# A change to a kernel

A Trainium2 kernel in raw Bass. Each change is traced through the code before it is run; then its result is given, and at the end why.

## The inputs

From the reference program:

~~~python
D_MODEL = 1024
BATCH = 1
SEQ = 512
DEPTH = 2
DEC_BATCH = 8
DEC_SEQ = 8
PAST_LEN = 2048
PAGE_SIZE = 128
HEAD_DIM = 64
MIX_WIDTH = D_MODEL
NSA_HEADS = 8
NSA_KV_HEADS = 2
NSA_GROUP = NSA_HEADS // NSA_KV_HEADS
NSA_WIDTH = NSA_HEADS * HEAD_DIM
KV_W = NSA_KV_HEADS * HEAD_DIM
CONV_CH = MIX_WIDTH - NSA_WIDTH
N_BRANCH = 3
CMP_BLOCK = 32
CMP_STRIDE = 16
CMP_HIDDEN = 128
SEL_BLOCK = 64
N_SELECT = 16
WINDOW = 512
CONV_WIDTH = 31
D_FF = 2816
FFN_CONV_WIDTH = 3
ROPE_THETA = 10000.0
EPS = 1e-6
Q_BLOCK = 128
GATE_COLS = NSA_HEADS * N_BRANCH
IN_COLS = NSA_WIDTH + 6 * KV_W + GATE_COLS + 2 * CONV_CH
kernel_name = "hymba_nsa_conformer_convffn_step"
~~~

The reference program's inputs, by name, type and shape:

~~~text
x_prompt: float32 [1, 512, 1024]
x_sample: float32 [8, 8, 1024]
cache_k_cmp: float32 [2, 160, 128, 2, 64]
cache_v_cmp: float32 [2, 160, 128, 2, 64]
cache_k_slc: float32 [2, 160, 128, 2, 64]
cache_v_slc: float32 [2, 160, 128, 2, 64]
state_k_win: float32 [2, 8, 512, 2, 64]
state_v_win: float32 [2, 8, 512, 2, 64]
state_conv: float32 [2, 8, 30, 512]
state_ffn_conv: float32 [2, 8, 2, 2816]
page_table: int32 [8, 16]
attn_norm: float32 [2, 1024]
w_in: float32 [2, 1024, 2328]
q_norm: float32 [2, 64]
k_norm: float32 [2, 3, 64]
kc_norm: float32 [2, 64]
cmp_pos: float32 [2, 32, 64]
cmp_w1_k: float32 [2, 2048, 128]
cmp_w2_k: float32 [2, 128, 64]
cmp_w1_v: float32 [2, 2048, 128]
cmp_w2_v: float32 [2, 128, 64]
conv_w: float32 [2, 31, 512]
conv_b: float32 [2, 512]
conv_ln_g: float32 [2, 512]
conv_ln_b: float32 [2, 512]
w_out: float32 [2, 1024, 1024]
ffn_norm: float32 [2, 1024]
w_up: float32 [2, 1024, 5632]
ffn_conv_w: float32 [2, 3, 2816]
ffn_conv_b: float32 [2, 2816]
w_down: float32 [2, 2816, 1024]
~~~

## The kernel

This version passes the check below. Parts that the changes do not touch are left out, as marked.

~~~python
from collections import defaultdict
from contextlib import ExitStack
import itertools
import concourse.bass as bass
import numpy as np
from concourse import mybir
F32 = mybir.dt.float32
BF16 = mybir.dt.bfloat16
I32 = mybir.dt.int32
U32 = mybir.dt.uint32
ALU = mybir.AluOpType
ACT = mybir.ActivationFunctionType
X = mybir.AxisListType.X
ds = bass.ds
P = 128
DM, SEQ, DEPTH, DB, DS, PAST, PAGE = 1024, 512, 2, 8, 8, 2048, 128
HD, NH, NKV, G = 64, 8, 2, 4
CC = 512
DFF = 2816
WIN, CW, FW = 512, 31, 3
NSEL, SELB = 16, 64
CH = 128
# ... lines 23 to 25 left out
NS = DB * DS
NT = SEQ + NS
HN = NT // 2
KD = DM // P
CT = CC // P
FT = DFF // P
# ... lines 32 to 35 left out
NPOOL = DB * (PAST // PAGE) * 5 // 4
NPR = DB // 2
NJOB = DB + 1
CHUNK = 16
NPAIR = CHUNK // 2
NCS = (PAST - 32) // CHUNK + 1
# ... lines 42 to 48 left out
XSEG = CW - 1 + DS
XS0 = CW - 1 + SEQ
XW = XS0 + DB * XSEG
# ... lines 52 to 58 left out
def host_tables():
    f = np.float32
    half = HD // 2
# ... lines 62 to 70 left out
    causal = np.zeros((P, SEQ), f)
# ... lines 72 to 96 left out
def host_layouts(a):
# ... lines 98 to 108 left out
    w1 = np.stack([a["cmp_w1_k"], a["cmp_w1_v"]], 1).reshape(DEPTH, 2, 16, P, CH).transpose(0, 3, 1, 2, 4)
# ... lines 110 to 121 left out
    hist = np.zeros((DEPTH, P, CT, DB, XSEG), f)
# ... lines 123 to 125 left out
    kvc = np.stack([blocks("cache_k_cmp"), blocks("cache_v_cmp")], 5).reshape(DEPTH, NPOOL, P, 256)
# ... lines 127 to 134 left out
def build(nc, I, O):
    ctx = ExitStack()
    with ctx:
# ... lines 138 to 141 left out
        XC = sb("XC", [P, CT, XW])
        WRt = sb("WR", [P, 4 * KD * P + 64])
        rA = sb("rA", [P, KD * NT])
        rB = sb("rB", [P, 2 * FT * P])
        rC = sb("rC", [P, FT * NT])
# ... lines 147 to 149 left out
        causal = sb("causal", [P, SEQ])
# ... lines 151 to 155 left out
        YB = sb("YB", [P, SEQ])
# ... lines 157 to 159 left out
        posb = sb("posb", [P, 2])
# ... lines 161 to 176 left out
        ps = ctx.enter_context(nc.psum_tensor("ps", [P, 8, 512], F32))
# ... lines 178 to 192 left out
        CX = [[r[:, a + n * i:a + n * (i + 1)] for i in range(2)] for r, a, n in cmp_at]
        CG = [[r[:, a + n * (2 + i):a + n * (3 + i)] for i in range(2)] for r, a, n in cmp_at]
        CX.append([KT[:, 0, 2 * NCS * i:2 * NCS * (i + 1)] for i in range(2)])
        CG.append([KT[:, 1, 2 * NCS * i:2 * NCS * (i + 1)] for i in range(2)])
        LATE = ((2, 1, ((0, 4), (1, 4))), (5, 3, ((0, 7), (1, 4))), (4, 0, ((0, 4), (1, 7))),
                (7, 1, ((0, 4), (1, 4))), (6, 3, ((0, 7), (1, 4))))
        late = [(3 + i, b, n, c, bank) for i, (b, c, hs) in enumerate(LATE) for n, bank in hs]
        HALVES = [late[1:4], late[4:7], late[7:10], []]
# ... lines 201 to 209 left out
        ZW = [[WD[:, 0, 0:KD * CHW], 0], [WD[:, 1, 0:KD * CHW], 0], [rC[:, zw:zw + KD * CHW], 0],
              [rC[:, zw + KD * CHW:zw + KD * CHW * 3 // 2], catT[:, 0:3, :].rearrange("p k n -> p (k n)")[:, 0:KD * CHW // 2]]]
        kvc = [rB[:, 0:5120], WRt[:, :], rD[:, 0:4096]]
# ... lines 213 to 218 left out
        PB = [[rA[:, 512 * i:512 * (i + 1)] for i in range(4)], [Z[:, i, 0:512] for i in range(4)],
              [XC[:, i, CW - 1:XS0] for i in range(4)]]
        PT = [rA[:, 2048 + 512 * i:2560 + 512 * i].rearrange("p (k n) -> p k n", n=P) for i in range(4)]
        CS = rA[:, 2048:3072]
        CT8 = rB[:, 4096:5120].rearrange("p (k n) -> p k n", n=P)
        cst = rA[:, 4096:4192]
        S = rA[:, 0:2704]
        near = [XC[:, :, CW - 1:XS0], rC[:, 6520:6520 + 4 * WIN].rearrange("p (i n) -> p i n", i=4)]
        KwT = [[at[:, e] for e in range(2)] for at in near]
        vwin = [[at[:, 2 + e] for e in range(2)] for at in near]
        VN = [rA[0:DS, 2704 + 512 * q:3216 + 512 * q].rearrange("p (e n) -> p e n", e=2) for q in range(2)]
        osb = rA[:, 3728:3792]
        ksT = [rB[:, 2048 * e:2048 * (e + 1)] for e in range(2)]
# ... lines 232 to 237 stand in the diff
        gth = [rD[:, 2304 + 576 * i:2880 + 576 * i] for i in range(2)]
        GBf = [rD[:, 594 * i:594 * (i + 1)] for i in range(2)]
# ... lines 240 to 244 left out
        WS = [XC[:, :, CW - 1:XS0].rearrange("p s (k n) -> p s k n", k=4),
# ... lines 246 to 254 left out
        DT4 = [rA[:, FH * HN:FH * HN + 5 * HN].rearrange("p (k n) -> p k n", k=5), catf[:, FH * HN:FH * HN + 5 * HN].rearrange("p (k n) -> p k n", k=5),
# ... lines 256 to 263 left out
        names = ("x_in0 x_in1 x_in2 x_in3 const_in pages_in const_ok idx_made setup par_in hist_in w1_in uc_out "
                 "wr_in0 wr_in1 wr_in2 wr_in3 wr_in4 wr_in5 wd_in0 wd_in1 zw_in2 zw_in3 unit_made z_made z_kept down_made wa_in wb_in va_in vb_in dt_made ds_made d_added sq_made sq_added sq_summed mu_made "
                 "var_made std_made h_made glu_gate glu_done conv_made mu_taken "
# ... lines 267 to 273 stand in the diff
        def counter():
            seen_of = defaultdict(int)
            def count(name, k=1):
# ... lines 277 to 282 stand in the diff
            return (2 * f + 4) % 6, (2 * f + 5) % 6
# ... lines 284 to 289 left out
        def _(sp):
# ... lines 291 to 296 left out
            def up_ring(l, n):
# ... lines 298 to 301 left out
                sp.dma_start(flat(ring6[s]), I["w_up"][l, n]).then_inc(sh[f"wr_in{s}"], 16)
            def qkv(l, ch):
                sp.dma_start(WD[:, ch % 2, 0:KD * CHW], I["w_qkv"][l, ch]).then_inc(sh[f"wd_in{ch % 2}"], 16)
# ... lines 305 to 308 left out
            def fetch_cmp(l, b):
                at = rows_at(b)
                for g, page in enumerate(pages(b)):
                    sp.dma_start(kvc[at][:, 256 * g:256 * (g + 1)],
                                 I["kvc"][l, ds(page, 1)].rearrange("a p e -> (a p) e")).then_inc(sh[f"kv_in{at}"], 16)
            def fetch_window(l, p):
                two = slice(2 * p, 2 * p + 2)
                sp.dma_start(near[p % 2][:, 0:2], I["kwT"][l, two].rearrange("e p n -> p e n")).then_inc(sh[f"win_in{p % 2}"], 16)
                sp.dma_start(near[p % 2][:, 2:4], I["state_v_win"][l, two].rearrange("e (p j) h d -> p e (j h d)", j=4)).then_inc(sh[f"win_in{p % 2}"], 16)
# ... lines 318 to 321 left out
            def fetch_keys(l, p, es=(0, 1)):
                for e in es:
                    for g, page in enumerate(pages(2 * p + e)):
                        sp.dma_start(ksT[e][:, P * g:P * (g + 1)],
                                     I["ksT"][l, ds(page, 1)].rearrange("a p e -> (a p) e")).then_inc(sh["ks_in"], 16)
            def down(l, m, a=0, b=FT):
                sp.dma_start(DW[m // 2 % 2][:, m % 2, a:b],
                             I["w_down"][l, m].rearrange("p (f n) -> p f n", f=FT)[:, a:b]).then_inc(sh[("wa_in", "va_in", "wb_in", "vb_in")[m % 4]], 16)
            for i in range(4):
                sp.dma_start(xT[:, 2 * i:2 * i + 2, :], I["x"][:, 2 * i:2 * i + 2, :]).then_inc(sh[f"x_in{i}"], 16)
            sp.dma_start(par[:, :], I["par"][0]).then_inc(sh["par_in"], 16)
            for s in range(2):
                ring(s, I["w_glu"][0, s])
            sp.dma_start(pgs[:, :], I["page_table"].rearrange("b m -> (b m)").rearrange("(a n) -> a n", a=1)).then_inc(sh["pages_in"], 16)
            for l in range(DEPTH):
# ... lines 337 to 343 left out
                if l == 0:
                    sp.dma_start(XC[:, :, XS0:XW], I["hist"][0].rearrange("p (c n) -> p c n", c=CT)).then_inc(sh["hist_in"], 16)
# ... lines 346 to 349 left out
                sp.dma_start(rD[:, 4096:8192], I["w1"][l]).then_inc(sh["w1_in"], 16)
# ... lines 351 to 354 left out
                sp.dma_start(ZW[2][0], I["w_qkv"][l, 2]).then_inc(sh["zw_in2"], 16)
                for i in range(2):
                    sp.dma_start(ZW[3][i], I["w_qkv"][l, 3, :, i * KD * CHW // 2:(i + 1) * KD * CHW // 2]).then_inc(sh["zw_in3"], 16)
# ... lines 358 to 360 left out
                sp.wait_ge(*count("glu_done", CT))
                sp.dma_start(O["uc"][l], XC[:, :, SEQ:XW]).then_inc(sh["uc_out"], 16)
# ... lines 363 to 366 left out
                sp.wait_ge(*count("hid_made", 2))
                fetch_cmp(l, 3)
# ... lines 369 to 378 stand in the diff
                fetch_window(l, 0)
# ... lines 380 to 382 left out
                sp.wait_ge(*count("qb_made"))
                fetch_window(l, 1)
                fetch_new(l, 1)
                for p in range(NPR):
                    sp.wait_ge(*count("slc_made"))
                    if p + 2 == NPR:
                        fetch_keys(l, p + 1, (0,))
                        sp.wait_ge(*count("hid_made", 2))
                        for s in range(4):
                            ring(s, I["w_out"][l, s])
                        count("hid_made", 2)
                    elif p == 0:
                        fetch_keys(l, 1, (0,))
                        sp.wait_ge(*count("hid_made", 2))
                        fetch_cmp(l, 4)
                        sp.wait_ge(*count("hid_made", 2))
                        fetch_cmp(l, 7)
                    elif p == 1:
                        fetch_keys(l, 2, (0,))
                        sp.wait_ge(*count("hid_made", 2))
                        fetch_cmp(l, 6)
                    sp.wait_ge(*count("pv_done"))
# ... lines 405 to 410 stand in the diff
                for n in range(2 * FT):
# ... lines 412 to 420 left out
                if l + 1 < DEPTH:
                    sp.dma_start(par[:, :], I["par"][l + 1]).then_inc(sh["par_in"], 16)
# ... lines 423 to 433 left out
        def _(pool):
# ... lines 435 to 438 left out
            pool.memset(XC[:, :, 0:CW - 1], 0.0).then_inc(sh["const_ok"], 1)
# ... lines 440 to 442 left out
            pool.dma_start(pgi[:, :], I["chunk_pages"]).then_inc(sh["const_in"], 16)
            for dst, name in ((ident, "c_ident"), (rope, "c_rope"), (causal, "c_causal"), (cmpm, "c_cmpm"),
                              (seen, "c_seen"), (winm, "c_winm"), (newm, "c_newm"), (ov, "c_ov"), (sub, "c_sub"), (grp, "c_grp")):
                pool.dma_start(dst[:, :], I[name]).then_inc(sh["const_in"], 16)
# ... lines 447 to 458 left out
            def layer(l):
# ... lines 460 to 481 left out
                if l == 0:
                    for d, s in (("s_k_win", "state_k_win"), ("s_v_win", "state_v_win")):
                        pool.dma_start(O[d].rearrange("l b w h d -> (l b) (w h d)")[:, 0:(WIN - DS) * P],
                                       I[s].rearrange("l b w h d -> (l b) (w h d)")[:, DS * P:WIN * P]).then_inc(sh["bulk_out"], 16)
# ... lines 486 to 490 left out
                for p in range(NPR):
# ... lines 492 to 494 left out
                    pool.wait_ge(*count("pv_done"))
# ... lines 496 to 515 left out
        def _(pe):
            mm, tr = pe.matmul, pe.transpose
# ... lines 518 to 568 left out
            def weights(ch, k):
                w, at = (ZW[3][1], k - KD // 2) if ch == 3 and k >= KD // 2 else (ZW[ch][0], k)
# ... lines 571 to 617 left out
            def second(n, nb, out, pick, cg, fresh=True):
# ... lines 619 to 683 left out
            def hidden(l, job, b, n, at={}, js=range(16), bank=None, taken=None):
                if n == 0 and js[0] == 0:
                    pe.wait_ge(*count(f"kv_in{rows_at(b)}", 256))
                if job:
                    pe.wait_ge(sh["cmp_in"], 16 * l + (taken or 2 * job + n - 1))
                elif n == 0:
                    pe.wait_ge(*count("w1_in", 16))
                    pe.wait_ge(*count("pos_in"))
                ins = blocks_mlp(ps[:, bank or 4 + 3 * n], kvc[rows_at(b)], n, NCS if job else PAST // CHUNK + 1, js, at)
                if js[-1] == 15:
                    ins.then_inc(sh["hid_made"], 1)
# ... lines 695 to 717 left out
            def prompt(l):
                laid = [0]
                def lay(steps):
                    job, b, n, c, bank = late[0]
# ... lines 722 to 774 left out
                pe.wait_ge(sh["cmp_in"], 16 * l + 5)
# ... lines 776 to 782 left out
                pe.wait_ge(sh["cmp_in"], 16 * l + 6)
# ... lines 784 to 792 left out
            def decode(l):
# ... lines 794 to 799 left out
                pe.wait_ge(*count("qb_made"))
                for p in range(NPR):
# ... lines 802 to 804 left out
                    for n in range(2):
# ... lines 806 to 809 left out
                        for e, h, r in itertools.product(range(2), range(2), range(2)):
                            out, rows = 64 * e + 32 * h, slice(HD * r, HD * (r + 1))
# ... lines 812 to 814 left out
                    ins.then_inc(sh["slc_made"], 1)
                    pe.wait_ge(*count(f"win_in{p % 2}", 32))
                    pe.wait_ge(sh["kct_kept"], NJOB * l + 2 * p + 3)
                    for e, h, r in itertools.product(range(2), range(2), range(2)):
                        out, rows = 64 * e + 32 * h, slice(HD * r, HD * (r + 1))
                        mm(ps[out:out + 32, 6 + r, WIN // 2 * r:WIN // 2 * (r + 1)], QD[rows, 2 * p + e, 32 * h:32 * (h + 1)],
                           KwT[p % 2][e][rows, WIN // 2 * h:WIN // 2 * (h + 1)], start=True, stop=True)
                    for n in range(2):
                        for e in range(2):
                            b = 2 * p + e
                            ins = mm(ob[e][:, 7, n * DS:(n + 1) * DS], q[e], KT[:, n, SEQ + b * DS:SEQ + (b + 1) * DS], start=True, stop=True)
                    ins.then_inc(sh["win_made"], 1)
                    for e in range(2):
# ... lines 828 to 843 stand in the diff
                        pe.wait_ge(sh["w_masked"], (l + 1) * NPR)
                        half_unit(WR[:, 1], 7, 0, rhs=catT, K=KD - 1)
                    pe.wait_ge(*count("pc_ready"))
                    mm(ps[0:NCS, 5, 256:384], S[:, 2576:2576 + NCS], grp[:, :], start=True, stop=True).then_inc(sh["pct_made"], 1)
                    pe.wait_ge(*count("w_exped"))
                    turn(range(16, 20), 6).then_inc(sh["stw_made"], 1)
                    if not more:
                        pe.wait_ge(*count("conv_done"))
                        first_left(KD - 1, KD).then_inc(sh["left_made"], 1)
# ... lines 853 to 860 stand in the diff
                        pe.wait_ge(*count("stw_kept"))
# ... lines 862 to 866 left out
                        right_conv(0, 4, CT, KD)
                        pe.wait_ge(sh["x_left"], KD * l + 2)
                        right_conv(1, 7, CT, KD - 1)
# ... lines 870 to 872 left out
                    if not more:
                        pe.wait_ge(sh["x_left"], KD * l + 3)
                    turn(range(20, 23), 5 if more else 6).then_inc(sh["st_made"], 1)
                    if more:
                        pe.wait_ge(*count("stw_kept"))
# ... lines 878 to 888 stand in the diff
                        pe.wait_ge(*count("st_kept", 2))
                    else:
                        right_conv(1, 7, KD - 1, KD)
                        pe.wait_ge(sh["x_left"], KD * l + 4)
                        right_conv(2, 5, CT, CT + 1)
                        pe.wait_ge(*count("st_kept", 5))
                    pe.wait_ge(*count("vs_in", 32))
                    def weigh(col, j, rows, value, start, stop):
                        for r in range(4):
                            ins = mm(ps[32 * r:32 * (r + 1), 0, col:col + HD], PTS[j // 12][0:rows, j % 12, 32 * r:32 * (r + 1)],
                                     value(r // 2)[:, HD * (r % 2):HD * (r % 2 + 1)], start=start, stop=stop)
                        return ins
# ... lines 901 to 917 stand in the diff
                    for j in range(4):
                        weigh(HD, 16 + j, P, lambda e: vwin[p % 2][e][:, j * P:(j + 1) * P], j == 0, False)
                    weigh(HD, 21, DS, lambda e: VN[p % 2][:, e, P:2 * P], False, True)
                    weigh(2 * HD, 22, NCS, lambda e: Vc[(2 * p + e) % 4][0:NCS, :], True, True).then_inc(sh["pv_done"], 1)
                    if more:
# ... lines 923 to 929 stand in the diff
                        right_conv(2, 5, CT + 1, KD - 1)
                    pe.wait_ge(*count("o_ready"))
                    tr(ps[0:HD, 1, 0:P], osb, ident[:, :]).then_inc(sh["ot_made"], 1)
                pe.wait_ge(sh["s_kept"], (l + 1) * NPR)
            def mix(l):
                pe.wait_ge(*count("x_left", 4))
                for n, bank in enumerate((4, 7, 5)):
                    if n == 2:
                        half_unit(WR[:, 2], 5, 1, rhs=catT, k0=KD - 1, first=CT, last=CT - 1)
                    half_unit(WR[:, n], bank, 1, rhs=catT, K=CT, first=CT, last=CT - 1).then_inc(sh["unit_made"], 1)
# ... lines 940 to 956 left out
            def expand(l):
# ... lines 958 to 964 left out
                def first(f):
# ... lines 966 to 1099 left out
        def _(act):
            seen_of, count = counter()
            def copy(out, in_):
                return act.activation(out, in_, ACT.Copy)
            act.wait_ge(sh["const_ok"], 5)
            touched = iter(range(1, 8))
            def touch():
                at = next(touched)
# ... lines 1108 to 1132 left out
            def z_kept(t, m):
                for ch in range(NCH):
                    act.wait_ge(*count("z_made"))
                    at = NS * (ch % 2) if t == 4 else 0
# ... lines 1137 to 1159 left out
            def tanhed(cg, nb):
                act.wait_ge(*count("cmp_in"))
                act.activation(cg[:, 0:2 * nb], cg[:, 0:2 * nb], ACT.Tanh, scale=0.7978845608028654).then_inc(sh["cmp_th"], 1)
# ... lines 1163 to 1171 left out
            def keys_kept(nb, to):
                act.wait_ge(*count("kct_made"))
                copy(to[:, 0:nb], ps[:, 6, P:P + nb]).then_inc(sh["kct_kept"], 1)
            def compress(l):
                bias_kept(l, 0)
                act.wait_ge(sh["conv_made"], CT * l + 3)
# ... lines 1178 to 1195 left out
                copy(KcT[4][HD:P, 32:32 + NCP], ps[HD:P, 6, P:P + NCP]).then_inc(sh["kct_kept"], 1)
# ... lines 1197 to 1200 left out
                copy(Vc[0][0:NCS, :], ps[0:NCS, 5, 0:P]).then_inc(sh["vct_kept"], 1)
# ... lines 1202 to 1210 left out
            def prompt(l):
# ... lines 1212 to 1229 left out
                def out_kept(v):
                    g, t = STEPS[v]
                    act.wait_ge(*count("o_made"))
                    copy(catT[:, g, t * P:(t + 1) * P], ps[:, 5, 0:P]).then_inc(sh["o_kept"], 1)
# ... lines 1234 to 1238 left out
                for i in range(2):
                    copy(CT8[:, 4 * i:4 * i + 4, :], ps[:, (5, 7)[i], :].rearrange("p (k n) -> p k n", n=P)).then_inc(sh["ct_kept"], 1)
                for v in range(16):
# ... lines 1242 to 1246 left out
                    if v == 3:
                        tanhed(CG[0][0], NCS)
                        tanhed(CG[0][1], NCS)
                out_kept(15)
                tanhed(CG[late[0][3]][0], NCS)
            def decode(l):
                for p in range(NPR):
                    more = p + 1 < NPR
                    tanh = [CG[c][n] for job, b, n, c, bank in HALVES[p]]
                    if more:
                        act.wait_ge(sh["pages_in"], 16)
# ... lines 1258 to 1263 stand in the diff
                                          I["ksT"][l, ds(pages[g], 1)].rearrange("a p e -> (a p) e")).then_inc(sh["ks_in"], 16)
                    act.wait_ge(*count("cmp_max"))
                    sc = S[:, 2576:2576 + NCS]
                    act.activation(sc, ps[:, 5, 16:16 + NCS], ACT.Exp, bias=st[:, 1:2], scale=SCALE, accum_out=st[:, 2:3]).then_inc(sh["cmp_exp"], 1)
                    act.wait_ge(*count("w_masked"))
                    act.activation(S[:, 2056:2576], S[:, 2056:2576], ACT.Exp, bias=st[:, 15:16], scale=SCALE, accum_out=st[:, 17:18]).then_inc(sh["w_exped"], 1)
                    if p == 0:
                        act.wait_ge(*count("ln_made", 4))
                    else:
                        act.wait_ge(*count("conv_done"))
# ... lines 1274 to 1292 stand in the diff
                        copy(PTS[n // 3][:, 4 * n % 12:4 * n % 12 + 4, :], ps[:, n, :].rearrange("p (k n) -> p k n", n=P)).then_inc(sh["st_kept"], 1)
                    act.wait_ge(*count("st_made"))
                    small = 5 if more else 6
                    copy(PTS[1][0:DS, 8:10, :], ps[0:DS, small, 0:2 * P].rearrange("p (k n) -> p k n", n=P))
                    copy(PTS[1][0:NCS, 10, :], ps[0:NCS, small, 2 * P:3 * P]).then_inc(sh["st_kept"], 1)
                    if more:
# ... lines 1299 to 1304 stand in the diff
                        keys_kept(NCS, KcT[bb % 4])
                    act.wait_ge(*count("ot_made"))
                    for h in range(2):
                        hp = slice(HD * h, HD * (h + 1))
                        ins = copy(catT[hp, 0:G, SEQ + 2 * p * DS:SEQ + 2 * (p + 1) * DS].rearrange("p g (e i) -> p e g i", e=2),
# ... lines 1310 to 1315 stand in the diff
                act.wait_ge(*count("gb_zero"))
                act.wait_ge(*count("unit_made", KD))
                def kept(f):
# ... lines 1319 to 1321 left out
                    copy(UH[f % 2], ps[:, 7 * (f % 2), 0:HN]).then_inc(sh["p1_kept"], 1)
                    seg = GBf[f % 2][:, FS0:FWD].rearrange("p (b n) -> p b n", b=DB)
                    copy(seg[:, :, 0:FW - 1], FP[:, f * 20 + 4:f * 20 + 20].rearrange("p (b n) -> p b n", b=DB)).then_inc(sh["g1_ready"], 1)
# ... lines 1325 to 1327 left out
                copy(gb[:, FW - 1:FW - 1 + HN], ps[:, 4, 0:HN])
# ... lines 1329 to 1332 left out
                copy(upf[0][:, HN:NT], ps[:, 0, 0:HN]).then_inc(sh["g1_ready"], 1)
# ... lines 1334 to 1346 left out
            def squares(ready, left=None, right=None, order=(6, 7)):
                def half(k, hf):
                    cols = slice(hf * HN, (hf + 1) * HN)
                    act.activation(sq2[k % 2][:, cols], xT[:, k, cols], ACT.Square).then_inc(sh["sq_made"], 1)
# ... lines 1351 to 1396 left out
        def _(dve):
            tt, ts, stt = dve.tensor_tensor, dve.tensor_scalar, dve.scalar_tensor_tensor
            seen_of, count = counter()
            def step(ins):
                ins.then_inc(sh["dve_step"], 1)
                dve.wait_ge(*count("dve_step"))
# ... lines 1403 to 1544 left out
            def ln_centre():
                dve.wait_ge(*count("mu_made"))
                step(ts(halves(lnmu), ps[:, 2:4, 0:HN], 1.0 / CC, None, ALU.mult))
                for c in range(CT):
                    tt(catT[:, CT + c, :], catT[:, CT + c, :], lnmu, ALU.subtract).then_inc(sh["mu_taken"], 1)
            def ln_var():
                dve.wait_ge(*count("sq_summed", CT))
# ... lines 1552 to 1557 left out
            def ln_scale(c):
                y = catT[:, CT + c, :]
# ... lines 1560 to 1562 left out
            def gelu_in(n, nb, s, bank=None):
                dve.wait_ge(*count("hid_made"))
                x, g = CX[s][n][:, 0:2 * nb], CG[s][n][:, 0:2 * nb]
# ... lines 1566 to 1571 stand in the diff
                stt(g, g, 1.0, x, ALU.add, ALU.mult).then_inc(sh["cmp_g"], 1)
            def key_means(nb):
# ... lines 1574 to 1581 left out
            def cmp_max():
# ... lines 1583 to 1590 left out
                tt(cs, cs, cst[:, 0:32].unsqueeze(2).to_broadcast([P, 32, 32]), ALU.subtract).then_inc(sh["cs_max"], 1)
# ... lines 1592 to 1626 left out
            def prompt(l):
                def mask(v):
# ... lines 1629 to 1633 left out
                    for h in range(2):
                        for e in range(2):
                            ins = dve.tensor_tensor_reduce(pb[2 * h + e][:, 0:n], ps[:, 2 * e + h, 0:n], causal[:, SEQ - n:SEQ],
# ... lines 1637 to 1639 left out
                def weight(v):
# ... lines 1641 to 1646 left out
                    step(tt(r.rearrange("p (h e) -> p h e", h=2), r.rearrange("p (h e) -> p h e", h=2), gate, ALU.mult))
                    n = (t + 1) * P
# ... lines 1649 to 1654 stand in the diff
                weight(0)
                gelu_in(1, NCS, 0, 4)
# ... lines 1657 to 1669 left out
                ins.then_inc(sh["qb_made"], 1)
                for v in range(1, 16):
# ... lines 1672 to 1676 left out
                    if v == 6:
                        gelu_out(0, NCS, 0)
                        gelu_out(1, NCS, 0)
# ... lines 1680 to 1685 stand in the diff
                s = st
                sc = S[:, 2576:2576 + NCS]
                dve.wait_ge(*count("gates_in", 256))
                for p in range(NPR):
                    more = p + 1 < NPR
                    dve.wait_ge(*count("win_made"))
# ... lines 1692 to 1696 left out
                    dve.wait_ge(*count("small_made"))
                    step(dve.tensor_reduce(s[:, 0:1], ps[:, 5, 16:16 + NCS], X, ALU.max))
                    ts(s[:, 1:2], s[:, 0:1], -SCALE, None, ALU.mult).then_inc(sh["cmp_max"], 1)
                    step(dve.tensor_reduce(s[:, 13:14], s[:, 9:12], X, ALU.max))
                    ts(s[:, 15:16], s[:, 13:14], -SCALE, None, ALU.mult).then_inc(sh["w_masked"], 1)
                    dve.wait_ge(*count("cmp_exp"))
# ... lines 1703 to 1718 stand in the diff
                    dve.wait_ge(*count("imp_made"))
                    dve.tensor_copy(cand[:, 1:1 + NCAND], ps[:, 5, 384:384 + NCAND]).then_inc(sh["imp_kept"], 1)
# ... lines 1721 to 1727 left out
                    dve.wait_ge(*count("slc_made"))
# ... lines 1729 to 1732 left out
                                                       1.0, -3.0e38, ALU.add, ALU.max, s[:, 4 + n:5 + n])
                    step(ins)
# ... lines 1735 to 1747 stand in the diff
                        add_half(1, 7, 0)
                    dve.wait_ge(*count("s_exped"))
# ... lines 1750 to 1752 left out
                    if more:
# ... lines 1754 to 1760 left out
                    dve.wait_ge(*count("pv_done"))
                    step(ts(osb, ps[:, 0, 0:HD], s[:, 16:17], None, ALU.mult))
# ... lines 1763 to 1770 stand in the diff
                    count(f"wr_in{s}", 16 * (2 * CT + KD) // 4)
                for n in range(6):
# ... lines 1773 to 1802 left out
            def weight_sums(f):
# ... lines 1804 to 1812 left out
                tt(S4[f % 3], wg[:, 4:8], w[:, 1], ALU.subtract).then_inc(sh["ws_made"], 1)
            def input_sums():
# ... lines 1815 to 1817 left out
                tt(HS[:, 0], a12, a11, ALU.subtract).then_inc(sh["t_made"], 1)
                tt(HS[:, 2], a22, a12, ALU.subtract).then_inc(sh["t_made"], 1)
                dve.wait_ge(*count("t_made", 2))
                tt(HS[:, 1], a22, HS[:, 0], ALU.subtract).then_inc(sh["t_made"], 1)
                dve.wait_ge(*count("t_made"))
                tt(HS[:, 3], a21, HS[:, 1], ALU.subtract).then_inc(sh["t_made"], 1)
# ... lines 1824 to 1998 left out
def kernel(**inputs):
# ... lines 2000 to 2002 left out
    arrays, I, O = {}, {}, {}
    laid = host_layouts({n: np.asarray(a) for n, a in inputs.items()})
    laid["chunk_pages"] = np.repeat(laid["page_table"], PAGE // CHUNK, 1).T
    for name, a in list(host_tables().items()) + list(laid.items()):
        a = np.ascontiguousarray(a)
        arrays["in_" + name] = a
        I[name] = nc.dram_tensor("in_" + name, a.shape, mybir.dt.from_np(a.dtype), kind="ExternalInput").ap()
    for name, shape in OUTS:
        O[name] = nc.dram_tensor("out_" + name, shape, F32, kind="ExternalOutput").ap()
# ... lines 2012 to 2023 left out
~~~

## The check

Each version is built for the chip and then run in the instruction-level simulator with its race detector on. The run must end, and the outputs must be finite and agree with the reference within bounds. A version can fail by a data race, a semaphore race, a deadlock, NaN or inf, wrong values, a read of memory that it has not written, or a refusal by the build. The simulator fills memory that was never written with NaN and refuses most reads of bytes that still belong to an earlier tile. The race detector takes semaphore waits and drains, with what follows from them, as order. Queue order serves between TensorE's matmuls and transposes, except in the row-tile case below; on another engine it does not order a compute instruction's write after an earlier compute instruction's read, whatever the distance. It also counts as data races, when nothing orders them, two engines on one PSUM bank and 32-partition quadrant, reads included; two matmuls from different row tiles of one tiling mode into one bank and quadrant; and two Pool instructions in which different Q7 cores both read or both write the same 16 partitions, the cores being counted from each operand's start partition. A wait on an engine's compute instruction covers its earlier compute instructions. Most reads of SBUF or PSUM bytes last written under another tensor's name are refused, padding included.

## Change 1, to the kernel above

~~~diff
--- before.py
+++ after.py
@@ -232,6 +232,9 @@
         vsl = [rC[:, 2048 * e:2048 * (e + 1)] for e in range(2)]
         PTS = [rB[:, 4096:5632].rearrange("p (k n) -> p k n", k=12), rC[:, 4096:5504].rearrange("p (k n) -> p k n", k=11)]
         w1 = [rD[:, 4096 + 2048 * i:6144 + 2048 * i].rearrange("p (j m) -> p j m", j=16) for i in range(2)]
+        kept = [rC[:, 8568:8824], rA[:, 4432:4560]]
+        wab = [[XC[:, c, XS0 + P * i:XS0 + P * (i + 1)] for c in range(CT) for i in range(2)],
+               [t[:, P * i:P * (i + 1)] for t in (YB, causal) for i in range(4)]]
         sq2 = [rD[:, 576 * i:576 * (i + 1)] for i in range(2)]
         nrs = rD[:, 1152:1728]
         sqa = rD[:, 1728:2304]
@@ -267,7 +270,7 @@
                  "ln_made ln_tanh conv_done head_sq head_ms head_rs qk_done kv_out gates_out gates_in pos_in tr_made tr_kept "
                  "posb_kept kv_in0 kv_in1 kv_in2 xt_tr xt_cp hid_made cmp_in cmp_th cmp_g cmp_out kn_sq kn_ms kn_rs kn_made "
                  "kct_made kct_kept kz_made vct_kept sc_made masked exped p_ready pt_made pt_kept cs_made cs_max cs_exped cs_ready ct_made ct_kept o_made o_kept ks_in vs_in "
-                 "win_in0 win_in1 new_in0 new_in1 pv_done qb_made small_made slc_made win_made cmp_max cmp_exp pc_ready pct_made pct_kept w_exped stw_made stw_kept o_ready ot_made "
+                 "win_in0 win_in1 new_in0 new_in1 pv_done qb_made small_made slc_made win_made cmp_max hb_made hb_kept hs_made hx_made ab_made causal_in cmp_exp pc_ready pct_made pct_kept w_exped stw_made stw_kept o_ready ot_made "
                  "imp_made imp_kept w_masked s_masked s_exped st_made st_kept s_kept x_upd x_left left_made t_made ws_made p1_made p1_kept first_made u_made last_made g1_ready c_taken gb_ready gc_done "
                  "fs_saved ff_tanh act_done gb_zero ff_out y_out bulk_out dve_step").split()
         sh = {n: ctx.enter_context(nc.semaphore(n)) for n in names}
@@ -277,6 +280,10 @@
                 seen_of[name] += k
                 return sh[name], seen_of[name]
             return seen_of, count
+        def each_other(ap, at, m):
+            return bass.AP(ap.tensor, ap.offset + 2 * at, [list(ap.ap[0]), [4, m], [1, 2]])
+        def thirds(bank):
+            return [ps[:, bank, P * i:P * (i + 1)].rearrange("p (m h) -> p m h", h=2) for i in range(3)]
         def rows_at(b):
             return 0 if b == 0 else 1 if b % 2 else 2
         def up_slots(f):
@@ -369,10 +376,6 @@
                 fetch_cmp(l, 2)
                 sp.wait_ge(*count("hid_made", 2))
                 fetch_keys(l, 0)
-                sp.wait_ge(*count("conv_made", CT))
-                sp.wait_ge(*count("uc_out", 16))
-                if l + 1 < DEPTH:
-                    sp.dma_start(XC[:, :, XS0:XW], I["hist"][l + 1].rearrange("p (c n) -> p c n", c=CT)).then_inc(sh["hist_in"], 16)
                 sp.wait_ge(*count("hid_made", 2))
                 fetch_cmp(l, 5)
                 sp.wait_ge(sh["pt_made"], 48 * l + 48 - BANKS[STEPS[15][1]])
@@ -405,6 +408,10 @@
                     if p + 2 < NPR:
                         fetch_window(l, p + 2)
                         fetch_new(l, p + 2)
+                if l + 1 < DEPTH:
+                    sp.wait_ge(sh["hid_made"], 16 * (l + 1))
+                    sp.dma_start(XC[:, :, XS0:XW], I["hist"][l + 1].rearrange("p (c n) -> p c n", c=CT)).then_inc(sh["hist_in"], 16)
+                    sp.dma_start(causal[:, :], I["c_causal"]).then_inc(sh["causal_in"], 16)
                 down(l, 0)
                 for s in range(4):
                     ring(s, I["w_out"][l, 4 + s])
@@ -828,16 +835,38 @@
                         ins = mm(ob[e][:, 5, 16:16 + NCS], q[e], KcT[(2 * p + e) % 4][:, 0:NCS], start=True, stop=True)
                     ins.then_inc(sh["small_made"], 1)
                     more = p + 1 < NPR
-                    def half(i, js=range(16)):
+                    def third(i, part, js=range(NPAIR)):
                         job, b, n, c, bank = HALVES[p][i]
-                        earlier = [h for h in late if h[0] * 2 + h[2] < job * 2 + n and h[4] == bank]
-                        hidden(l, job, b, n, js=js, bank=bank, taken=2 * earlier[-1][0] + earlier[-1][2] + 1 if earlier else 6)
+                        if part == 0 and js[0] == 0:
+                            if n == 0:
+                                pe.wait_ge(*count(f"kv_in{rows_at(b)}", 256))
+                            if i == 2:
+                                pe.wait_ge(sh["hb_kept"], 9 * l + 3 * p + 1)
+                            elif p:
+                                pe.wait_ge(sh["hb_kept"], 9 * l + 3 * p - (0 if i == 0 else 1))
+                            elif i == 0:
+                                pe.wait_ge(sh["cmp_in"], 16 * l + 7)
+                        if part == 2 and js[0] == 0:
+                            pe.wait_ge(sh["hs_made"], 9 * l + 3 * p + i + 1)
+                            if p == 0:
+                                pe.wait_ge(sh["ab_made"], 2 * l + 2 - n)
+                        rows = kvc[rows_at(b)][:, 0:32 * PAST // CHUNK].rearrange("p (m q e) -> p q m e", q=2, e=32)[:, 1 if part == 1 else 0]
+                        for j in js:
+                            o = n * 16 + j * 2
+                            w = (w1[n][:, NPAIR + j, :], w1[n][:, j, :], wab[n][j])[part]
+                            ins = mm(thirds(bank)[part], w, rows[:, :, o:o + 2], start=j == 0, stop=j == NPAIR - 1)
+                        if js[-1] == NPAIR - 1 and part != 1:
+                            ins.then_inc(sh["hid_made" if part else "hb_made"], 1)
                     def first_left(k0, K):
                         return half_unit(WR[:, 0], 4, 0, rhs=catT, k0=k0, K=K)
                     def right_conv(n, bank, k0, K):
                         half_unit(WR[:, n], bank, 1, rhs=catT, k0=k0, K=K, first=CT, last=CT - 1)
+                    pe.wait_ge(*count("cmp_max"))
                     if more:
-                        half(0)
+                        third(0, 0)
+                        third(0, 1)
+                        third(1, 0)
+                        third(0, 2)
                     else:
                         first_left(5, KD - 1)
                         pe.wait_ge(*count("wr_in1", 16))
@@ -853,8 +882,14 @@
                     pe.wait_ge(*count("pct_kept"))
                     mm(ps[:, 5, 384:384 + NCAND], PcT[0:NCS, :], ov[0:NCS, :], start=True, stop=True).then_inc(sh["imp_made"], 1)
                     if more:
-                        half(1)
-                        half(2, range(9) if p < 2 else range(16))
+                        third(1, 1)
+                        third(1, 2)
+                        third(2, 0)
+                        if p < 2:
+                            third(2, 1, range(4))
+                        else:
+                            third(2, 1)
+                            third(2, 2)
                     else:
                         half_unit(WR[:, 1], 7, 0, rhs=catT, k0=KD - 1).then_inc(sh["left_made"], 1)
                         pe.wait_ge(*count("wr_in2", 16))
@@ -878,11 +913,11 @@
                         ca, cb = JOBS[p][0][1], JOBS[p][1][1]
                         keys_second(l, 2 * p + 3, NCS, sample_pick, CG[ca])
                         if p < 2:
-                            half(2, range(9, 11))
+                            third(2, 1, range(4, 8))
                         else:
                             pe.wait_ge(*count("conv_done", 3))
                             pe.wait_ge(*count("wr_in0", 16))
-                            pe.wait_ge(sh["cmp_in"], 16 * (l + 1))
+                            pe.wait_ge(sh["hb_kept"], 9 * (l + 1))
                             first_left(0, 2)
                         pe.wait_ge(*count("st_kept", 3))
                         values_second(l, 2 * p + 3, 2, CG[ca])
@@ -901,17 +936,17 @@
                     for j in range(16):
                         weigh(0, j, P, lambda e: vsl[e][:, j * P:(j + 1) * P], j == 0, False)
                         if j == 5 and p < 2:
-                            half(2, range(11, 12))
+                            third(2, 2, range(1))
                         if j == 5 and p == 2:
                             first_left(2, 3)
                         if j == 11 and more:
                             if p < 2:
-                                half(2, range(12, 14))
+                                third(2, 2, range(1, 3))
                             else:
                                 first_left(3, 4)
                             keys_T(NCS)
                             if p < 2:
-                                half(2, range(14, 15))
+                                third(2, 2, range(3, 5))
                             keys_second(l, 2 * p + 4, NCS, sample_pick, CG[cb])
                     pe.wait_ge(*count(f"new_in{p % 2}", 32))
                     weigh(0, 20, DS, lambda e: VN[p % 2][:, e, 0:P], False, True)
@@ -923,7 +958,7 @@
                         values_second(l, 2 * p + 4, 3, CG[cb])
                         keys_T(NCS)
                         if p < 2:
-                            half(2, range(15, 16))
+                            third(2, 2, range(5, 8))
                         else:
                             first_left(4, 5)
                     else:
@@ -1258,6 +1293,13 @@
                         pages = nc.values_load_multi_w_load_instructions(pgs[0:1, (2 * p + 3) * 16:(2 * p + 4) * 16],
                                                                          engines=[mybir.EngineType.Activation], min_val=0, max_val=NPOOL - 1,
                                                                          skip_runtime_bounds_check_because="page_table holds indices of pages of the pool")[1]
+                    def thirds_kept(i):
+                        act.wait_ge(sh["hid_made"], 16 * l + 8 + 3 * p + i)
+                        if 3 * p + i:
+                            act.wait_ge(sh["hx_made"], 9 * l + 3 * p + i)
+                        bank = HALVES[p][i][4]
+                        copy(kept[0], ps[:, bank, 0:2 * P])
+                        copy(kept[1], ps[:, bank, 2 * P:3 * P]).then_inc(sh["hb_kept"], 1)
                     def fetch_keys(gs):
                         for g in gs:
                             act.dma_start(ksT[1][:, P * g:P * (g + 1)],
@@ -1274,19 +1316,22 @@
                     act.activation(thl, catT[:, CT + p, :], ACT.Tanh, scale=0.5).then_inc(sh["ln_tanh"], 1)
                     act.wait_ge(*count("slc_made"))
                     if more:
-                        fetch_keys(range(8))
+                        fetch_keys(range(7))
                     act.wait_ge(*count("pct_made"))
                     copy(PcT[0:NCS, :], ps[0:NCS, 5, 256:384]).then_inc(sh["pct_kept"], 1)
                     act.wait_ge(*count("stw_made"))
                     copy(PTS[1][:, 4:8, :], ps[:, 6, :].rearrange("p (k n) -> p k n", n=P)).then_inc(sh["stw_kept"], 1)
                     if more:
-                        tanhed(tanh[0], NCS)
-                        fetch_keys(range(8, 16))
+                        thirds_kept(0)
+                        fetch_keys(range(7, 13))
                     act.wait_ge(*count("s_masked"))
                     act.activation(S[:, 0:2056], S[:, 0:2056], ACT.Exp, bias=st[:, 14:15], scale=SCALE, accum_out=st[:, 16:17]).then_inc(sh["s_exped"], 1)
                     if more:
+                        tanhed(tanh[0], NCS)
+                        thirds_kept(1)
                         tanhed(tanh[1], NCS)
                         if p == 2:
+                            thirds_kept(2)
                             tanhed(tanh[2], NCS)
                     for n in range(4):
                         act.wait_ge(*count("st_made"))
@@ -1299,6 +1344,7 @@
                         ba, bb = JOBS[p][0][0], JOBS[p][1][0]
                         keys_squared(NCS)
                         values_kept(NCS, Vc[ba % 4], 2)
+                        fetch_keys(range(13, 16))
                         keys_kept(NCS, KcT[ba % 4])
                         keys_squared(NCS)
                         values_kept(NCS, Vc[bb % 4], 3)
@@ -1310,6 +1356,7 @@
                                    ps[0:HD, 1, 0:P].rearrange("p (e h g i) -> p e h g i", e=2, h=2, g=G)[:, :, h])
                     ins.then_inc(sh["s_kept"], 1)
                     if p < 2:
+                        thirds_kept(2)
                         tanhed(tanh[2], NCS)
                 act.wait_ge(*count("conv_done"))
             def expand(l):
@@ -1566,6 +1613,31 @@
                 step(ts(x, ps[:, bank or 4 + 3 * n, 0:2 * nb], posb[:, n:n + 1], None, ALU.add))
                 step(stt(g, x, 0.044715, x, ALU.mult, ALU.mult))
                 stt(g, g, 1.0, x, ALU.add, ALU.mult).then_inc(sh["cmp_in"], 1)
+            def row_sums(b, n):
+                dve.wait_ge(*count("hb_made"))
+                rows = kvc[rows_at(b)][:, 0:32 * PAST // CHUNK].rearrange("p (m q e) -> p q m e", q=2, e=32)[:, :, :, 16 * n:16 * (n + 1)]
+                tt(rows[:, 0], rows[:, 0], rows[:, 1], ALU.add).then_inc(sh["hs_made"], 1)
+            def gelu_in_joined(n, s, bank):
+                dve.wait_ge(*count("hb_kept"))
+                count("hid_made")
+                first, second, third = [t.rearrange("p (m h) -> p m h", h=2) for t in (kept[0][:, 0:P], kept[0][:, P:2 * P], kept[1])]
+                even, odd = each_other(CX[s][n], 0, 64), each_other(CX[s][n], 1, 63)
+                step(tt(even, first, second, ALU.add))
+                stt(odd, second[:, 0:63], posb[:, n:n + 1], first[:, 1:64], ALU.add, ALU.add)
+                stt(even, third, posb[:, n:n + 1], even, ALU.add, ALU.subtract).then_inc(sh["hx_made"], 1)
+                dve.wait_ge(*count("hx_made"))
+                x, g = CX[s][n][:, 0:2 * NCS], CG[s][n][:, 0:2 * NCS]
+                step(stt(g, x, 0.044715, x, ALU.mult, ALU.mult))
+                stt(g, g, 1.0, x, ALU.add, ALU.mult).then_inc(sh["cmp_in"], 1)
+            def weight_sums_of(n):
+                if n:
+                    for t, i in ((YB, 0), (causal, 4)):
+                        ins = tt(t.rearrange("p (j m) -> p j m", j=4), w1[1][:, i:i + 4], w1[1][:, NPAIR + i:NPAIR + i + 4], ALU.add)
+                else:
+                    ins = tt(XC[:, :, XS0:XS0 + 2 * P].rearrange("p c (i m) -> p c i m", i=2),
+                             w1[0][:, 0:NPAIR].rearrange("p (c i) m -> p c i m", i=2),
+                             w1[0][:, NPAIR:2 * NPAIR].rearrange("p (c i) m -> p c i m", i=2), ALU.add)
+                ins.then_inc(sh["ab_made"], 1)
             def gelu_out(n, nb, s):
                 x, g = CX[s][n][:, 0:2 * nb], CG[s][n][:, 0:2 * nb]
                 dve.wait_ge(*count("cmp_th"))
@@ -1649,6 +1721,8 @@
                     for i in range(4):
                         ins = ts(pb[i][:, 0:n], pb[i][:, 0:n], st[:, c + 8 + i:c + 9 + i], None, ALU.mult)
                     ins.then_inc(sh["p_ready"], 1)
+                if l:
+                    dve.wait_ge(sh["causal_in"], 16 * l)
                 mask(0)
                 cmp_weight()
                 mask(1)
@@ -1680,6 +1754,9 @@
                     if v in (5, 8, 9, 12):
                         ln_scale((5, 8, 9, 12).index(v))
                 count("pt_made", sum(BANKS[t] for g, t in STEPS[13:]))
+                weight_sums_of(1)
+                dve.wait_ge(sh["uc_out"], 16 * (l + 1))
+                weight_sums_of(0)
                 dve.wait_ge(*count("kv_out", 16 * 12))
                 gelu_in(0, NCS, late[0][3], late[0][4])
             def decode(l):
@@ -1703,16 +1780,18 @@
                     step(ts(s[:, 3:4], s[:, 2:3], 1e-30, None, ALU.max))
                     step(dve.reciprocal(s[:, 3:4], s[:, 3:4]))
                     ts(sc, sc, s[:, 3:4], None, ALU.mult).then_inc(sh["pc_ready"], 1)
+                    halves_of = [(n, c, bank) for job, b, n, c, bank in HALVES[p]]
+                    rows_of = [(b, n) for job, b, n, c, bank in HALVES[p]]
+                    if more:
+                        row_sums(*rows_of[0])
                     y = catT[:, CT + p, :]
                     dve.wait_ge(*count("ln_tanh"))
                     step(ts(thl, thl, 0.5, 0.5, ALU.mult, ALU.add))
                     tt(y, y, thl, ALU.mult).then_inc(sh["conv_done"], 1)
-                    halves_of = [(n, NCS, c) for job, b, n, c, bank in HALVES[p]]
-                    banks_of = [bank for job, b, n, c, bank in HALVES[p]]
                     if p == 0:
                         gelu_out(0, NCS, late[0][3])
                     if more:
-                        gelu_in(*halves_of[0], banks_of[0])
+                        row_sums(*rows_of[1])
                     else:
                         dve.wait_ge(*count("left_made"))
                         add_half(0, 4, 0)
@@ -1735,13 +1814,15 @@
                     step(dve.tensor_reduce(s[:, 12:13], s[:, 4:9], X, ALU.max))
                     ts(s[:, 14:15], s[:, 12:13], -SCALE, None, ALU.mult).then_inc(sh["s_masked"], 1)
                     if more:
-                        gelu_out(*halves_of[0])
-                        gelu_in(*halves_of[1], banks_of[1])
+                        gelu_in_joined(*halves_of[0])
+                        row_sums(*rows_of[2])
+                        gelu_out(halves_of[0][0], NCS, halves_of[0][1])
+                        gelu_in_joined(*halves_of[1])
                         if p == 2:
-                            gelu_in(*halves_of[2], banks_of[2])
-                        gelu_out(*halves_of[1])
+                            gelu_in_joined(*halves_of[2])
+                        gelu_out(halves_of[1][0], NCS, halves_of[1][1])
                         if p == 2:
-                            gelu_out(*halves_of[2])
+                            gelu_out(halves_of[2][0], NCS, halves_of[2][1])
                         key_means(NCS)
                     else:
                         dve.wait_ge(*count("left_made"))
@@ -1763,8 +1844,8 @@
                     step(stt(osb, ps[:, 0, HD:2 * HD], s[:, 17:18], osb, ALU.mult, ALU.add))
                     stt(osb, ps[:, 0, 2 * HD:3 * HD], GR[:, p * 3:p * 3 + 1], osb, ALU.mult, ALU.add).then_inc(sh["o_ready"], 1)
                     if p < 2:
-                        gelu_in(*halves_of[2], banks_of[2])
-                        gelu_out(*halves_of[2])
+                        gelu_in_joined(*halves_of[2])
+                        gelu_out(halves_of[2][0], NCS, halves_of[2][1])
             def mix(l):
                 dve.wait_ge(*count("unit_made", 2 * CT))
                 for s in range(4):
~~~

### Trace

**Step 1. The diff, hunk by hunk.**
- Layout: `kept` = rC[8568:8824] and rA[4432:4560]; `wab` over XC[:, c, XS0:XS0+256], YB and causal.
- Names: hb_made, hb_kept, hs_made, hx_made, ab_made, causal_in, all used; hx_made and hb_made belong to the thirds.
- Helpers: `each_other`, a stepped pattern; `thirds`, three 128-column views of a bank.
- SP: the hist load moves behind decode and a causal reload joins it; the conv_made and uc_out waits go.
- PE: `half` becomes `third` (banks 4 and 7), with a new cmp_max wait.
- ACT: `thirds_kept`, and key fetches split 7/6/3.
- DVE: `row_sums`, `gelu_in_joined`, `weight_sums_of`, the causal_in wait, a new order.

**Step 2. Algebra.** NCS = 2016/16+1 = 127 and NPAIR = 8. With E_m and O_m the even and odd chunks, part 0 gives B·E, part 1 gives A·O, and part 2 gives (A+B)(E+O). Even windows need A·E_m + B·O_m, which is third − (first+second). `stt(even, third, posb, even, ADD, SUBTRACT)` forms (third+posb)−even. Odd windows need A·O_m + B·E_{m+1}, which is `second[:, 0:63]` + `first[:, 1:64]` + posb. The bias enters each once.

**Step 3. Indices.** `each_other(…,0,64)` ends at column 4·63+1 = 253; `(…,1,63)` ends at 2+4·62+1 = 251. Together they fill 0..253, exactly the 2·NCS = 254 columns. The rhs is [128,64,2] and the output [128,64,2], 128 fp32 columns; three make 384 ≤ 512. `wab[0][j]` with j = 2c+i matches `(c i)`; `wab[1]` is YB for j 0..3 and causal for 4..7, matching `i:i+4`. XC has 8·38 = 304 columns past XS0, so 256 fit. Partitions stay in dim 0.

**Step 4. Does a `start=True` spoil a neighbouring third?** By the Trainium skill's PSUM page, a first matmul clears bits over the bank but not data. Bank 4 takes (0,0) in full, (0,1) in full, then (0,2); the bank-7 group lies between. The split (2,1) runs 0..3 and 4..7 before (2,2) begins, so no group is open when another starts in its bank.

**Step 5. Bank assignment.** HALVES[0] is (job3,n1,bank4), (job4,n0,7), (job4,n1,4). HALVES[1] has banks 4,7,4, and HALVES[2] has 4,7,4. For p=0, i=0 waits cmp_in 16l+7, job 3 n=0's read of bank 4. i=2 waits hb_kept 9l+3p+1, the copy of i=0. At p=1, i=0 waits 9l+3 (all of p=0) and i=1 waits 9l+2, the bank-7 copy. These fit.

**Step 6. Bank 7 at p=0, i=1 has no wait of its own, and is issued earlier than before.** Window scores and both new-key scores were just put there for DVE. Does DVE finish first? The new `pe.wait_ge(*count("cmp_max"))` covers every DVE instruction before `ts(s[:, 1:2]…)`. The bank-7 readers are in left-out lines. The old half(1) followed imp_made with no wait on s_masked, so they had to precede pc_ready. The printed lines from small_made to pc_ready read only bank 5 and SBUF, so those readers sit before cmp_max. The wait closes it.

**Step 7. Bank 7 against the next trip's window matmuls.** The reader is now ACT in `thirds_kept(1)`. ACT's st_kept copies follow it, and PE waits st_kept before finishing the trip. At p=2, bank 4 is released by `hb_kept, 9*(l+1)` before `first_left(0, 2)`.

**Step 8. Row sums in place.** `row_sums` waits hb_made, so part 0 has read E. It writes only q=0 at columns 16n..16n+15, while part 1 reads q=1. The other n uses the other sixteen columns, so bytes are disjoint. Part 2 waits hs_made 9l+3p+i+1. The kv DMA reaches DVE through PE's kv_in wait. SP refills a slot after hid_made, incremented by part 2, which waited for DVE.

**Step 9. hid_made numbering.** Eight jobs give 16 per layer; job 3 n=1 is number 8, matching `16 * l + 8 + 3 * p + i`. SP's target for `fetch_cmp(l, 5)` works out at 6, then 8, 10, 12, 14 and a bare count to 16. Consistent.

**Step 10. Kept buffers.** `thirds_kept` number k waits hx_made ≥ 9l+k, except k=0 of layer 0. At k=0 of layer 1 no wait is issued, but the last read was in layer 0's decode, long covered by ACT's waits on DVE. hx_made follows both `odd` and `even` writes and the first `step`. kept[0] begins where near[1] ends (6520+2048 = 8568); kept[1] ends at 4560 < 4608. Other tenants in left-out layout lines cannot be checked.

**Step 11. Deadlock walk, p=0.** PE (0,0), (0,1), (1,0) need only cmp_max and kv_in. DVE row_sums(0) after pc_ready releases (0,2). row_sums(1) has hb_made 2 already; it releases (1,2). ACT copies i=0 after stw_kept, releasing (2,0). DVE reaches s_masked without third 2, then joined(0), then row_sums(2), whose hb_made 3 exists. ACT goes s_exped, tanh 0, copy 1, tanh 1. PE's (2,2) ends after pv_done; ACT copies it after s_kept, and p=1's (0,0) waits for that. At p=2, ACT copies 2 after tanh 1 while DVE does joined(1) then joined(2). No cycle.

**Step 12. Weight sums.** ab_made is 2l+1 after n=1 and 2l+2 after n=0; PE asks 2l+2−n. Does writing XC race with conv readers, since conv_made is not waited? DVE passed `ln_centre` and `ln_scale`, which need mu_made and so every channel's conv; uc_out 16(l+1) covers the DMA. causal's last mask read is followed by `step` waits in `weight`. w1 arrived before PE's hid_made, which DVE has waited on. YB's other users are left out.

**Step 13. Moved loads.** hist and causal are issued after hid_made 16(l+1), so all `wab` reads are over. Layer 1 waits causal_in 16 before `mask(0)`. The hist consumer's wait is left out but its count is unchanged. The removed SP counts could only matter to left-out SP waits.

**Step 14. Key fetches.** 7+6+3 = 16 pages, all after slc_made; ks_in totals are unchanged. The last three precede work that PE finishes before the next trip.

**Step 15. Weighing.** No printed line gives a fault. The riskiest new access is third(1,0) into bank 7, closed by the cmp_max wait; next come unseen tenants of `kept` and YB. The forecast is a pass.

Verdict before the run: it passes the check (chance of passing: 80 in 100).

### Result

The version passed the check. It also gave the right result on a Trainium2 chip.

## Why change 1 passed

A near version failed with a data race:

~~~text
RaceCondition: Single-core race (core 0)
WRITE(rC) without proper synchronization with prior op READ(rC) which is DVE instruction #642, but this WRITE is only synchronized with DVE instructions through #640.
Prior Instruction I-14337 : DVE TensorScalarPtr wait:S[hb_kept]>=1 out=[dt.float32@rC_set+5760:[[12672, 128], [4, 63], [1, 2]]] in=[dt.float32@rC_set+8696:[[12672, 128], [1, 126]], dt.float32@posb_set+1:[[2, 128], [1, 1]], dt.float32@rC_set+8570:[[12672, 128], [1, 126]]] op0=AluOpType.add reverse0=False op1=AluOpType.add reverse1=False apply_transpose=False is_tensor_scalar_addr=False is_scalar_tensor_tensor=True is_tensor_tensor_scan=False negate_second_output=False 
[cut]
~~~

From that version to this one:

~~~diff
--- before.py
+++ after.py
@@ -1622,7 +1622,8 @@
                 count("hid_made")
                 first, second, third = [t.rearrange("p (m h) -> p m h", h=2) for t in (kept[0][:, 0:P], kept[0][:, P:2 * P], kept[1])]
-                stt(each_other(CX[s][n], 1, 63), second[:, 0:63], posb[:, n:n + 1], first[:, 1:64], ALU.add, ALU.add)
-                step(tt(first, first, second, ALU.add))
-                stt(each_other(CX[s][n], 0, 64), third, posb[:, n:n + 1], first, ALU.add, ALU.subtract).then_inc(sh["hx_made"], 1)
+                even, odd = each_other(CX[s][n], 0, 64), each_other(CX[s][n], 1, 63)
+                step(tt(even, first, second, ALU.add))
+                stt(odd, second[:, 0:63], posb[:, n:n + 1], first[:, 1:64], ALU.add, ALU.add)
+                stt(even, third, posb[:, n:n + 1], even, ALU.add, ALU.subtract).then_inc(sh["hx_made"], 1)
                 dve.wait_ge(*count("hx_made"))
                 x, g = CX[s][n][:, 0:2 * NCS], CG[s][n][:, 0:2 * NCS]
~~~

The easiest place to break was `gelu_in_joined`, where one DVE routine reads the first and second thirds more than once.

The near version issued `stt(each_other(CX[s][n], 1, 63), second[:, 0:63], ...first[:, 1:64]...)` and then `tt(first, first, second, ALU.add)`, with no wait between them. The message fits. The prior read takes rC+8696, which is 8568+128 (`second`), and rC+8570, which is 8568+2 (`first[:, 1:64]`). It is DVE #642, while the write to rC is covered only through #640. The writer's text is cut, but the lines that differ point to this `tt`.

The rule is the checker's: queue order on DVE does not order a write after an earlier read.

This version never writes `kept` on DVE. `step(tt(even, first, second, ALU.add))` puts the sum in the even columns of CX and waits for it. The `odd` instruction writes only the other columns. The last `stt` rewrites `even` element for element, after that wait. ACT is the only writer of `kept`. It waits for `hx_made` before every copy except the first of each layer, and that increment covers the earlier `odd` read too. Whether the near order would harm a chip is not run.

The trace in hindsight. The forecast was right. Step 10 comes nearest with "hx_made follows both `odd` and `even` writes and the first `step`". It never asks whether DVE writes `kept` after reading it, which is where the near version raced; step 15 ranks bank 7 first instead.

Step 10 also says ACT waits "except k=0 of layer 0"; `if 3 * p + i:` skips k=0 in both layers, as its next sentence half admits. Step 11 says that (0,0), (0,1) and (1,0) "need only cmp_max and kv_in", but at p=0 the (0,0) third also waits for `cmp_in` 16l+7, as step 5 says; DVE issues that increment at the end of its prompt work, before decode, so no cycle follows.

The recounts in steps 3, 5 and 9 hold: columns 253 and 251, banks 4, 7, 4, and SP targets 6 to 16.

Step 6 infers the unseen bank-7 readers from the old `half(1)`. Steps 10 and 12 rest on left-out tenants of rC, rA and YB. The pass settles these doubts for the simulator, and the chip run gave the right result.

To carry over. When a change combines several results on DVE, check each in-place write against earlier DVE reads of the same bytes, and look for a wait between them or a destination nobody has just read.
